# A change to a kernel

A Trainium2 kernel in raw Bass. Each change is traced through the code before it is run; then its result is given, and at the end why.

## The inputs

From the reference program:

~~~python
D_MODEL = 1024
BATCH = 1
SEQ = 512
DEPTH = 2
CHUNK = 64
MEM_LEN = 256
N_MIXERS = 2
N_A = (DEPTH + 1) // 2
N_B = DEPTH // 2
D_LRU = D_MODEL // 2
LRU_BLOCKS = 8
LRU_BLK = D_LRU // LRU_BLOCKS
CONV_WIDTH = 4
LRU_C = 8.0
FOX_HEADS = 8
FOX_HD = 64
FOX_WIDTH = FOX_HEADS * FOX_HD
Q_BLOCK = 128
XA_HEADS = 4
XA_HD = 128
XA_WIDTH = XA_HEADS * XA_HD
D_FF = 4 * D_MODEL
EPS = 1e-6
NEG_INF = -1e30
D_RWKV = D_MODEL // 2
HEAD_SIZE = 64
N_HEADS = D_RWKV // HEAD_SIZE
D_DECAY_LORA = max(32, int(round(1.8 * D_MODEL ** 0.5 / 32)) * 32)
D_AAA_LORA = max(32, int(round(1.8 * D_MODEL ** 0.5 / 32)) * 32)
D_MV_LORA = max(32, int(round(0.7 * D_MODEL ** 0.5 / 32)) * 32)
D_GATE_LORA = max(32, int(round(0.6 * D_MODEL ** 0.8 / 32)) * 32)
D_POOL = D_MODEL // 2
POOL_WINDOWS = (2, 4, 8, 16)
N_POOL_GROUPS = len(POOL_WINDOWS)
POOL_GROUP = D_POOL // N_POOL_GROUPS
D_FF_2 = ((8 * D_MODEL // 3 + 255) // 256) * 256
N_IN = N_SHIFT + D_POOL + 2 * D_MODEL
def setup_inputs(seed=0):
    out = dict(first_inputs(seed))
    for name, value in second_inputs(seed + 1).items():
        if name != "x":
            out[name + "_2"] = value
    return out
def setup_inputs(seed=0):
    import zlib
    import numpy as np
    out = dict(_drawn_inputs(seed))
    spreads = {}
    factors = {'norm_mem': 8.0,
     'xa_q_gain': 8.0,
     'xa_k_gain': 8.0,
     'b_rgate': 8.0,
     'b_igate': 8.0,
     'fox_q_gain': 8.0,
     'fox_k_gain': 8.0,
     'norm1_g_2': 3.423,
     'v_down_2': 5.148,
     'mu_v_2': 8.0,
     'w_up_2': 8.0,
     'a0_2': 8.0,
     'a_up_2': 3.713,
     'v0_2': 41.435,
     'v_up_2': 5.525,
     'k_k_2': 35.336,
     'k_a_2': 5.481,
     'r_k_2': 2.855,
     'lnx_g_2': 7.761,
     'lnx_b_2': 64.0,
     'pool_scale_2': 5.754,
     'norm2_g_2': 7.276}
    for name, (base, spread) in spreads.items():
        noise = np.random.default_rng([zlib.crc32(name.encode()), seed]).standard_normal(out[name].shape)
        drawn = base * np.exp(spread * noise) if base else spread * noise
        out[name] = __import__('jax').numpy.asarray(drawn.astype(out[name].dtype))
    for name, factor in factors.items():
        out[name] = (out[name] * factor).astype(out[name].dtype)
    return out
~~~

## The kernel

This version passes the check below. Parts that the changes do not touch are left out, as marked.

~~~python
from contextlib import ExitStack
import concourse.bass as bass
from concourse import mybir
F32 = mybir.dt.float32
F32R = mybir.dt.float32r
ALU = mybir.AluOpType
ACT = mybir.ActivationFunctionType
AX = mybir.AxisListType
P = 128
D = 1024
T = 512
KT = D // P
NT = T // P
MEM = 256
# ... lines 15 to 17 left out
FOX_H = 8
# ... lines 19 to 21 left out
SLAB = 256
# ... lines 23 to 29 left out
ADA_COLS = 192
N_MOD = 6 * D
# ... lines 32 to 56 left out
class Plan:
    def __init__(self):
        self.job = {}
        self.slab = {}
# ... lines 61 to 63 left out
    def add(self, *key):
        assert key not in self.job, key
        self.job[key] = self.n
        self.n += 1
    def slab_jobs(self, name, layer, s, blocks):
        self.slab[name, layer, s] = len(self.last)
# ... lines 70 to 72 left out
    def lin(self, name, layer, slabs, blocks=2):
        for s in range(slabs):
            self.slab_jobs(name, layer, s, blocks)
    def mixed(self, name, layer, slabs, blocks, other, other_layer, first):
        for s in range(slabs):
            self.slab_jobs(name, layer, s, blocks)
            if s == 0:
                for i in range(4):
                    self.add(other, other_layer, first + i)
# ... lines 82 to 89 left out
    def walk(self):
# ... lines 91 to 96 left out
        for l in range(2):
            self.add("ms", 2 * l)
# ... lines 99 to 119 stand in the diff
            self.add("ms", 2 * l + 1)
# ... lines 121 to 129 stand in the diff
                self.lin("vl", l, 1, 1)
            self.slab_jobs("r2", l, 0, 2)
# ... lines 132 to 197 left out
    def mark(self, ins):
        self.n += 1
        ins.then_inc(self.sem, 1)
# ... lines 201 to 203 left out
    def settle(self):
        self.eng.wait_ge(self.sem, self.n)
def program(nc, d, out):
    plan = Plan()
    J = plan.job
    VEC = vector_rows()
    ctx = ExitStack()
    with ctx:
# ... lines 212 to 221 left out
        vec = sb("vec", [P, 3 * P])
# ... lines 223 to 225 left out
        mean_128 = sb("mean_128", [P, P])
        mean_64 = sb("mean_64", [P, P])
        sum_64 = sb("sum_64", [P, P])
        ones = sb("ones", [P, 8])
# ... lines 230 to 239 left out
        mod = sb("mod", [P, 2, 48])
        gmod = sb("gmod", [P, 4, 8])
# ... lines 242 to 244 left out
        gq8 = sb("gq8", [P, 2])
# ... lines 246 to 251 left out
        ho = sb("ho", [P, 2 * KT * T])
        e = ExitStack()
        mh = sb("mh", [P, KT, T], F32R, e)
        ml = sb("ml", [P, KT, T], F32R, e)
        e.close()
        mo = sb("mo", [P, 2 * KT * T])
        REST = 16 * 1024
        rest = sb("rest", [P, REST])
        def carve(buf, off, *shape):
            n = 1
            for x in shape:
                n *= x
            assert off + n <= buf.shape[1], (off, shape)
            v = buf[:, off:off + n]
            names = "abcd"[:len(shape)]
            if len(shape) == 1:
                return v
            return v.rearrange(f"p ({' '.join(names)}) -> p {' '.join(names)}",
                               **{k: s for k, s in zip(names, shape)})
        B = 4 * T
# ... lines 272 to 285 left out
        ada_acc = carve(rest, B + 9 * T + 2 * KT * ADA_COLS, N_MOD)
        mK = [carve(rest, B, 4, MEM), carve(rest, 0, 4, MEM)]
        mV = [carve(rest, B + 2 * T, MT_, T), carve(rest, 2 * T, MT_, T)]
        XQ = carve(rest, B + 4 * T, 4, T)
        o = B + 8 * T
        U = carve(rest, o, 4, T + 3)
        G = carve(rest, o + B + 12, 4, T)
        UC = carve(rest, o + 2 * B + 12, 4, T)
        WR = carve(rest, o + 3 * B + 12, 4, P)
        WI = carve(rest, o + 3 * B + 12 + T, 4, P)
        RB = carve(ho, 0, 4, T)
        IB = carve(ho, B, 4, T)
        DB = carve(ho, 2 * B, 4, T)
# ... lines 299 to 311 stand in the diff
        GL = carve(rest, o, 2, T)
        ST = carve(rest, o + 2 * T, 3, 4, HD)
# ... lines 314 to 333 left out
        mixed = [K2[:, t, :] for t in range(4)] + [A2[:, t, :] for t in range(4)]
# ... lines 335 to 337 left out
        def S(name):
            if name not in made:
                made[name] = ctx.enter_context(nc.semaphore(name))
            return made[name]
# ... lines 342 to 347 left out
        s_aug = S("decay_rows_landed")
# ... lines 349 to 357 left out
        ada_done = S("ada_done")
        block = ctx.enter_context(nc.Block())
        def V(name, i=0, rows=P):
            c = VEC[name][0] + i
            return vec[0:rows, c:c + 1]
        def bank(job):
            return psum[:, job % BANKS, :]
        def half(x):
            return x[:, None, :]
        def ready(eng, job, more=0):
            eng.wait_ge(written, job + 1 + more)
        def evacuated(eng, job, more=0):
            eng.wait_ge(bank_read[job % BANKS], job // BANKS + 1 + more)
# ... lines 371 to 384 left out
        def _(sp):
            sp.dma_start(x_tok, d["x"][0].rearrange("(t p) f -> p t f", p=P)).then_inc(s_x, 16)
            sp.dma_start(mem_tok, d["mem"][0].rearrange("(t p) f -> p t f", p=P)).then_inc(s_mem, 16)
            def cols(w):
                return w.rearrange("(k p) n -> p k n", p=P)
            def slab(g, src, K=KT, n=SLAB, more=0):
                if g >= 2:
                    sp.wait_ge(raw_used, g - 1 + more)
                sp.dma_start(raw[:, g % 2, 0:K, 0:n], src).then_inc(landed[g % 2], 16)
            def lin(name, layer, w, col, slabs=2):
                for s in range(slabs):
                    slab(plan.slab[name, layer, s], cols(w)[:, :, col + s * SLAB:col + (s + 1) * SLAB])
            for l in range(2):
# ... lines 398 to 412 stand in the diff
                    for i in range(4):
                        slab(g0 + i, cols(d["w_mlp_in"][l])[:, :, bass.ds(c * D + i * SLAB, SLAB)], more=8 * c)
# ... lines 415 to 453 left out
            sp.wait_ge(s_out, 16 * NT)
        @block.gpsimd
        def _(pool):
# ... lines 457 to 504 left out
            pool.sem_inc(hid_done, 2)
            pool.sem_inc(ada_done, 16)
            per = N_MOD // ADA_COLS // CHUNKS1
            for l in range(2):
                if l:
# ... lines 510 to 515 stand in the diff
                for c in loop(pool, CHUNKS1):
                    for s in range(per):
                        pool.wait_ge(ada_done, 8 * (n0 + s) + 8 + c * (8 * per))
# ... lines 519 to 531 left out
        def _(act):
            q = Seq(act, S("act_seq"))
            def hi(g, c=0, slabs=0, last=None, jobs=0):
                if g >= len(plan.last):
                    return
                act.wait_ge(landed[g % 2], 16 * (g // 2 + 1) + 8 * slabs * c)
                if g >= 2:
                    act.wait_ge(written, (plan.last[g - 2] if last is None else last) + 1 + jobs * c)
                act.activation(whi[:, g % 2, :, :], raw[:, g % 2, :, :], ACT.Copy).then_inc(hi_done, 1)
            def free(ins, job):
                ins.then_inc(bank_read[job % BANKS], 1)
            def evac(name, layer, dest, slabs=range(2), n=T, func=ACT.Copy):
                for s in slabs:
                    hi(plan.slab[name, layer, s] + 1)
                    for b in range(2):
                        j = J[name, layer, s, b]
                        ready(act, j)
                        free(act.activation(dest(2 * s + b), bank(j)[:, 0:n], func), j)
            def evac_tokens(name, layer, dest, tiles, slabs=range(2)):
                for s in slabs:
                    hi(plan.slab[name, layer, s] + 1)
                    for b in range(tiles):
                        j = J[name, layer, s, b]
                        ready(act, j)
                        free(act.activation(dest[:, b, s * SLAB:(s + 1) * SLAB], bank(j)[:, 0:SLAB], ACT.Copy), j)
# ... lines 557 to 571 left out
            def squares(sq, tiles):
                for i, x in enumerate(tiles):
                    act.activation(sq[:, i, :], x, ACT.Square).then_inc(S("head_sq"), 1)
            def roots(rs, l, first, n=T):
                for i in range(4):
                    j = J["hn", l, first + i]
# ... lines 578 to 584 stand in the diff
                            ready(act, J[name + "_t", l, i - 2])
                        for s, (dst, src, scale) in enumerate(parts(i)):
# ... lines 587 to 590 left out
                    if 1 <= i <= units:
                        j = J[name + "_t", l, i - 1]
                        ready(act, j)
                        if i >= 3:
# ... lines 595 to 604 stand in the diff
                act.dma_start(vrows[c % P:c % P + n, c // P, :], src).then_inc(s_vec, 16)
# ... lines 606 to 637 left out
            act.activation(cact[:, :], vec[:, VEC["c_2"][0]:VEC["c_2"][0] + 8], ACT.Silu).then_inc(S("c_act"), 1)
# ... lines 639 to 652 left out
            for l in range(2):
                norm_squares(2 * l)
                if l == 0:
                    for i in range(4):
                        evacuated(act, J["memT", i])
                    for m in range(2):
                        for t in range(KT):
                            act.activation(mh[:, t, m * MEM:(m + 1) * MEM], memT[:, t, :], ACT.Copy,
                                           scale=V("norm_mem", 8 * m + t)).then_inc(S("mem_hi"), 1)
                norm_root(2 * l)
                norm_hi(2 * l)
                if l == 0:
# ... lines 665 to 667 left out
                    squares(m_sq, [mK[0][:, t, :] for t in range(4)])
                    evac_tokens("memv", 0, mV[0], MT_, [0])
# ... lines 670 to 729 stand in the diff
                    def fox_o(i, p):
                        h, t = i // NT, i % NT
# ... lines 732 to 734 left out
                def xa_parts(i):
                    b = bank(J["xa_s", l, i])
                    return [(a_p[:, i % 2, s * MEM:(s + 1) * MEM], b[:, s * MEM:(s + 1) * MEM], float(P) ** -0.5)
# ... lines 738 to 743 stand in the diff
                norm_root(2 * l + 1)
                norm_hi(2 * l + 1)
                g0, j0, n0 = plan.slab["up", (l, 0), 0], J["up", (l, 0), 0, 0], 32 * l
                for c in loop(act, CHUNKS1):
                    for i in range(8):
                        hi(g0 + i + 1, c, 8, j0 + 2 * i - 1, 16)
                        for b in range(2) if i < 4 else ():
# ... lines 751 to 755 left out
                            act.activation(mh[:, m, :], f_t[:, m % 2, :], ACT.Square).then_inc(hid_hi, 1)
            for l in range(2):
# ... lines 758 to 870 left out
                def gated(i, g0, j0, n0, c):
# ... lines 872 to 878 left out
                    for b in range(2):
                        m, j = 2 * i + b, j0 + 4 * i + 2 + b
                        evacuated(act, j, 3 * c)
                        act.activation(mh[:, m, :], f_v[:, m % 2, :], ACT.Copy).then_inc(hid_hi, 1)
# ... lines 883 to 900 left out
        def _(dve):
            q = Seq(dve, S("dve_seq"))
            def free(ins, job):
                ins.then_inc(bank_read[job % BANKS], 1)
            def f32(x):
                return x.bitcast(F32)
            def lo(g, more=0):
                if g >= len(plan.last):
                    return
                dve.wait_ge(hi_done, g + 1 + more)
                dve.tensor_tensor(wlo[:, g % 2, :, :], raw[:, g % 2, :, :], f32(whi[:, g % 2, :, :]), ALU.subtract)\
                   .then_inc(raw_used, 1)
            def lows(name, layer, slabs):
                for s in slabs if type(slabs) is list else range(slabs):
                    lo(plan.slab[name, layer, s] + 1)
            def norm(ni, gain, shift=None, between=None):
# ... lines 917 to 928 left out
                for t in range(KT + 1):
                    if t < KT:
                        if 3 <= t and ni < 8:
                            dve.wait_ge(S("norm_lo"), 8 * ni + t - 2)
                        if ni < 8:
                            dst = n_val[:, t % 3, :]
                        else:
                            dst = o_val[:, t, :]
                        dve.scalar_tensor_tensor(dst, xT[:, t, :], gain(t), n_rstd, ALU.mult, ALU.mult)\
                           .then_inc(S("norm_val"), 1)
                    if t >= 1 and ni < 8:
                        s = t - 1
                        dve.wait_ge(S("norm_hi"), 8 * ni + s + 1)
                        if shift:
                            b = mod[:, shift[0], shift[1] + s:shift[1] + s + 1]
                            dve.scalar_tensor_tensor(hl[:, s, :], n_val[:, s % 3, :], b, f32(hh[:, s, :]),
                                                     ALU.add, ALU.subtract).then_inc(S("norm_lo"), 1)
# ... lines 946 to 948 left out
            def head_norm(rs, l, first, i, parts, n=T):
                evacuated(dve, J["hn", l, first + i])
                q.mark(dve.reciprocal(rs[:, i, 0:n], rs[:, i, 0:n]))
                q.settle()
                for out, x, gain, r in parts:
                    ins = dve.scalar_tensor_tensor(out, x, gain, rs[r, i, 0:n], ALU.mult, ALU.mult)
                ins.then_inc(S("head_done"), 1)
            every = slice(0, P)
            def softplus_tail(x, e, s, u, p, dst, scale):
# ... lines 958 to 972 left out
                q.settle()
# ... lines 974 to 981 stand in the diff
                        c = 2 * (i % 2)
                        ready(dve, j)
                        src = bank(j)[:, 0:parts * n].rearrange("p (a n) -> p a n", a=parts)
# ... lines 985 to 990 left out
                    if 1 <= i <= units:
# ... lines 992 to 996 left out
                        for s in range(parts):
# ... lines 998 to 1007 stand in the diff
                    free(dve.tensor_tensor(xT[:, t, :], xT[:, t, :], bank(j), ALU.add), j)
# ... lines 1009 to 1023 left out
            dve.tensor_tensor(tiny[:, 2, 0:4], tiny[:, 4, 0:4], vec[:, c:c + 4], ALU.max).then_inc(S("lam_abs"), 1)
# ... lines 1025 to 1033 left out
            for l in range(2):
                def mem_lo():
                    for m in range(2):
                        for t in range(KT):
                            ms = slice(m * MEM, (m + 1) * MEM)
                            dve.wait_ge(S("mem_hi"), 8 * m + t + 1)
                            dve.scalar_tensor_tensor(ml[:, t, ms], memT[:, t, :], V("norm_mem", 8 * m + t),
                                                     f32(mh[:, t, ms]), ALU.mult, ALU.subtract).then_inc(S("mem_lo"), 1)
                def x_tiles(t):
                    return [(XQ[:, t, :], XQ[:, t, :], V("xa_q_gain", l), every)]
# ... lines 1044 to 1060 stand in the diff
                            q.mark(dve.tensor_scalar(UC[:, t, :], U[:, t, 0:T], V("conv_w", t), V("conv_b", t), ALU.mult, ALU.add))
                        for j in range(1, 4):
                            q.settle()
                            for t in ts:
                                ins = dve.scalar_tensor_tensor(UC[:, t, :], U[:, t, j:j + T], V("conv_w", 4 * j + t),
                                                               UC[:, t, :], ALU.mult, ALU.add)
                                if j < 3:
# ... lines 1068 to 1099 stand in the diff
                        dve.memset(x[HD:HD + 2, :, :], 1.0).then_inc(S("decay_rows_one"), 1)
# ... lines 1101 to 1136 stand in the diff
                        at = (slice(a, a + HD), h // 2, slice(t * P, (t + 1) * P))
                        return ml[at], mh[at], p[a:a + HD, 0:P]
                    attention("fox", l, 4 * FOX_H, 8, lambda i: (1, P * (i % NT + 1)), 1.0, None, fox_o)
                def xa_o(i, p):
# ... lines 1141 to 1146 stand in the diff
                        j = J["wo", l, s, b]
# ... lines 1148 to 1153 left out
                for c in loop(dve, CHUNKS1):
                    for i in range(8):
# ... lines 1156 to 1158 left out
                        for k in range(KT):
# ... lines 1160 to 1162 left out
                            else:
                                dve.wait_ge(ada_done, a0 + 8 * i + k + 64 * c)
                                ins = dve.scalar_tensor_tensor(acc, w, cact[:, k:k + 1], acc, ALU.mult, ALU.add)
                            ins.then_inc(ada_done, 1)
                        for b in range(2):
                            m, j = 2 * i + b, j0 + 2 * i + b
                            if i < 4:
# ... lines 1170 to 1175 left out
                                dve.tensor_tensor(ml[:, m, :], f_v[:, m % 2, :], f32(mh[:, m, :]), ALU.subtract)\
                                   .then_inc(hid_done, 1)
# ... lines 1178 to 1195 stand in the diff
                    shifted[0] += 1
                    dve.wait_ge(S("shift_own"), SHIFT_TILES * l + shifted[0])
# ... lines 1198 to 1219 left out
                dve.tensor_tensor(SG, C2, SG, ALU.subtract).then_inc(S("cum_decay"), 1)
                before_tiles(1, "k2", 1, K2)
                evacuated(dve, J["k2", l, 1, 1])
                for t in range(4):
                    dve.tensor_scalar(KK[:, t, :], K2[:, t, :], V("k_k_2", 4 * l + t), None, ALU.mult).then_inc(S("kk_raw"), 1)
# ... lines 1225 to 1236 left out
                dve.sem_inc(S("kk_done"), 1)
# ... lines 1238 to 1387 left out
                        dve.tensor_tensor(mixed[2 * p + b], BON[:, b, :], BON[:, 2 + b, :], ALU.add).then_inc(S("mixed"), 1)
# ... lines 1389 to 1398 left out
                def gated(i, g0, j0, n0, c):
# ... lines 1400 to 1407 left out
                    for b in range(2):
                        m = 2 * i + b
                        dve.wait_ge(hid_hi, n0 + m + 1 + 8 * c)
                        dve.tensor_tensor(ml[:, m, :], f_v[:, m % 2, :], f32(mh[:, m, :]), ALU.subtract).then_inc(hid_done, 1)
# ... lines 1412 to 1436 left out
        def _(pe):
            todo = [0]
            def start(*key, c=0, jobs=0):
                j = J[key]
                assert j == todo[0], (key, j, todo)
                todo[0] += 1
                if j >= BANKS:
                    pe.wait_ge(bank_read[j % BANKS], j // BANKS + (jobs // BANKS) * c)
                return bank(j)
            def done(ins):
                ins.then_inc(written, 1)
# ... lines 1448 to 1451 left out
            def linear(name, layer, s, operand, K=KT, blocks=2, n=T, before=None, c=0, slabs=0, jobs=0):
                g = plan.slab[name, layer, s]
                pe.wait_ge(raw_used, g + 1 + slabs * c)
                xh, xl = operand
                for b in range(blocks):
                    p = start(name, layer, s, b, c=c, jobs=jobs)
                    for k in range(K):
                        if before and b == 0:
                            before(k)
                        w = (slice(0, P), g % 2, k, slice(b * P, (b + 1) * P))
                        ins = three(p[:, 0:n], whi[w], wlo[w], xh[:, k, 0:n], xl[:, k, 0:n], k == 0, k == K - 1)
                    done(ins)
            def linear_tokens(name, layer, s, operand, tiles):
# ... lines 1465 to 1480 left out
            def normed(ni):
                return lambda k: pe.wait_ge(S("norm_lo"), 8 * ni + k + 1)
            def head_means(l, first, m, sq, n=T):
                for i in range(4):
# ... lines 1485 to 1490 stand in the diff
                        done(scores(i, start(name + "_s", l, i)))
                    if 1 <= i <= units:
                        pe.wait_ge(S("att_probs"), base + i)
# ... lines 1494 to 1510 left out
            for i in range(4):
# ... lines 1512 to 1515 left out
                        ins = pe.transpose(p[:, a:a + P], mem_tok[:, s, (2 * i + t) * P:(2 * i + t + 1) * P], ident[:, :])
                done(ins)
# ... lines 1518 to 1523 stand in the diff
                    for s in range(2):
                        linear("memk", 0, s, mem_operand[0], n=MEM)
# ... lines 1526 to 1559 stand in the diff
                        n = P * (t + 1)
                        a = HD + 2
                        pe.matmul(p[:, 0:n], qaug[0:a, hd, t * P:(t + 1) * P], kaug[0:a, hd, 0:n], start=True, stop=False)
# ... lines 1563 to 1575 left out
                pe.wait_ge(S("head_done"), 8 if l == 0 else 24)
# ... lines 1577 to 1594 left out
                def mixer_out(k):
                    if k >= 4:
                        evacuated(pe, J["xa_o", l, 2 * (k - 4) + 1])
                    elif l == 0:
                        pe.wait_ge(S("lru_lo"), 1)
# ... lines 1600 to 1605 left out
                for c in loop(pe, CHUNKS1):
                    for s in range(4):
                        linear("up", (l, 0), s, h, before=normed(2 * l + 1) if s == 0 else None, c=c, slabs=8, jobs=16)
                    for s in range(4):
# ... lines 1610 to 1622 stand in the diff
                    linear("vl", l, 0, h, blocks=1)
# ... lines 1624 to 1652 left out
                for m in range(NT):
# ... lines 1654 to 1679 left out
                    pe.wait_ge(S("inv_start"), 4 * (NT * l + m) + 4)
# ... lines 1681 to 1840 left out
~~~

## The check

Each version is built for the chip and then run in the instruction-level simulator with its race detector on. The run must end, and the outputs must be finite and agree with the reference within bounds. A version can fail by a data race, a semaphore race, a deadlock, NaN or inf, wrong values, a read of memory that it has not written, or a refusal by the build. The simulator fills memory that was never written with NaN and refuses most reads of bytes that still belong to an earlier tile.

## Change 1, to the kernel above

~~~diff
--- before.py
+++ after.py
@@ -99,21 +99,21 @@
             if l == 0:
                 self.lin("memk", 0, 2)
                 self.mixed("memv", 0, 2, 2, "hn", 0, 0)
-                for name in ("u", "gate", "xq"):
-                    self.lin(name, l, 2)
+                self.lin("u", 0, 2)
+                self.lin("xq", 0, 2)
+                self.mixed("gate", 0, 2, 2, "hn", 0, 4)
                 for t in range(4):
                     self.add("rgate", t)
                     self.add("igate", t)
-                self.mixed("memk", 1, 2, 2, "hn", 0, 4)
+                self.lin("memk", 1, 2)
                 self.lin("memv", 1, 2)
             else:
-                self.mixed("q", l, 2, 2, "hn", 1, 0)
-                self.mixed("k", l, 2, 2, "hn", 1, 4)
-                self.mixed("v", l, 2, 4, "hn", 1, 8)
+                self.add("mod", 0)
                 self.lin("f", l, 1, 1)
-                self.lin("xq", l, 2)
-                for i in range(4):
-                    self.add("hn", l, 12 + i)
+                self.mixed("xq", l, 2, 2, "hn", 1, 0)
+                self.mixed("q", l, 2, 2, "hn", 1, 4)
+                self.mixed("k", l, 2, 2, "hn", 1, 8)
+                self.mixed("v", l, 2, 4, "hn", 1, 12)
                 self.attend("fox", l, 4 * FOX_H)
             self.attend("xa", l, 2 * XA_H)
             self.lin("wo", l, 4)
@@ -121,9 +121,10 @@
             for c in range(CHUNKS1):
                 self.lin("up", (l, c), 4)
                 self.lin("down", (l, c), 4)
-            self.add("mod", l)
         for l in range(2):
             self.add("ms", 4 + 2 * l)
+            if l == 0:
+                self.add("mod", 1)
             self.lin("lat", l, 1)
             self.lin("gl1", l, 1, 1)
             if l:
@@ -299,13 +300,13 @@
         vtok = carve(rest, o, NT, T)
         qaug = carve(rest, o + B, FOX_H, T)
         kaug = carve(rest, o + B + FOX_H * T, FOX_H, T)
-        fbuf = carve(ho, 3 * B, 4, T)
+        fbuf = carve(rest, o, 4, T)
+        fwork = carve(rest, B + 4 * T, 2, T)
         a_p = carve(ho, 2 * B, 2, T)
         a_t = carve(ho, 2 * B + 2 * T, 2, T)
         m_sq = carve(rest, o + 3 * B + 12 + 2 * T, 4, MEM)
         m_rs = carve(rest, o + 3 * B + 12 + 4 * T, 4, MEM)
-        x_sq = carve(ho, 3 * B, 4, T)
-        x_rs = carve(rest, o + 3 * B + 12 + 2 * T, 4, T)
+        x_sq = carve(rest, o + 3 * B + 12 + 2 * T, 4, T)
         h_sq, h_rs, qraw, kraw = (carve(mo, i * B, 4, T) for i in range(4))
         R2, K2, A2, KK, BON = (carve(rest, (1 + i) * B, 4, T) for i in range(5))
         o = 6 * B
@@ -398,15 +399,15 @@
                 if l == 0:
                     lin("memk", 0, d["w_mem_kv"][0], 0)
                     lin("memv", 0, d["w_mem_kv"][0], T)
-                    for i, name in enumerate(("u", "gate", "xq")):
+                    for i, name in ((0, "u"), (2, "xq"), (1, "gate")):
                         lin(name, l, d["w_in_a"][0], i * T)
                     lin("memk", 1, d["w_mem_kv"][1], 0)
                     lin("memv", 1, d["w_mem_kv"][1], T)
                 else:
+                    slab(plan.slab["f", l, 0], cols(d["w_in_b"][0])[:, :, 3 * T:3 * T + P], n=P)
+                    lin("xq", l, d["w_in_b"][0], 3 * T + FOX_H)
                     for i, name in enumerate(("q", "k", "v")):
                         lin(name, l, d["w_in_b"][0], i * T)
-                    slab(plan.slab["f", l, 0], cols(d["w_in_b"][0])[:, :, 3 * T:3 * T + P], n=P)
-                    lin("xq", l, d["w_in_b"][0], 3 * T + FOX_H)
                 lin("wo", l, d["w_out"][l], 0, 4)
                 g0 = plan.slab["up", (l, 0), 0]
                 for c in loop(sp, CHUNKS1):
@@ -510,6 +511,13 @@
                     pool.wait_ge(S("decay_rows"), 2)
                     pool.dma_start(qaug[HD:HD + 1, :, :], fbuf[0:FOX_H, 0, :]).then_inc(s_aug, 16)
                     pool.dma_start(kaug[HD + 1:HD + 2, :, :], fbuf[0:FOX_H, 1, :]).then_inc(s_aug, 16)
+                else:
+                    pool.wait_ge(S("lru_a"), 1)
+                    pool.tensor_tensor(DB, RB, RB, ALU.mult).then_inc(S("lru_a2"), 1)
+                    evacuated(pool, J["igate", 3])
+                    pool.tensor_tensor(IB, IB, UC, ALU.mult).then_inc(S("lru_iu"), 1)
+                    pool.wait_ge(S("lru_scan"), 4)
+                    pool.tensor_tensor(UC, UC, G, ALU.mult).then_inc(S("lru_y"), 1)
                 ready(pool, J["ms", 2 * l + 1])
                 w = d["ada_w_2"][l].rearrange("(k p) n -> p k n", p=P)
                 n0 = l * CHUNKS1 * per
@@ -578,7 +586,7 @@
                     ready(act, j)
                     free(act.activation(rs[:, i, :], bank(j)[:, 0:n], ACT.Sqrt, bias=epst[:, 0:1]), j)
             def attention(name, l, units, base, parts, cols, o):
-                for i in range(units + 2):
+                for i in range(units + 3):
                     if i < units:
                         act.wait_ge(S("att_max"), base + i + 1)
                         if i >= 2:
@@ -595,10 +603,10 @@
                             ready(act, J[name + "_o", l, i - 3])
                         n = cols(i - 1)
                         free(act.activation(a_t[:, (i - 1) % 2, 0:n], bank(j)[:, 0:n], ACT.Copy), j)
-                    if i >= 2:
-                        j = J[name + "_o", l, i - 2]
+                    if i >= 3:
+                        j = J[name + "_o", l, i - 3]
                         ready(act, j)
-                        dst, src = o(i - 2, bank(j))
+                        dst, src = o(i - 3, bank(j))
                         act.activation(dst, src, ACT.Copy).then_inc(S("att_hi"), 1)
             def rows(name, src):
                 c, n = VEC[name]
@@ -670,60 +678,66 @@
                     roots(m_rs, 0, 0, MEM)
                     evac_tokens("memv", 0, mV[0], MT_, [1])
                     evac("u", l, lambda t: U[:, t, 3:T + 3])
-                    evac("gate", l, lambda t: G[:, t, :], func=ACT.Gelu_apprx_tanh)
                     evac("xq", l, lambda t: XQ[:, t, :])
+                    for i in range(4):
+                        evacuated(act, J["xq", l, i // 2, i % 2])
+                    act.wait_ge(S("head_done"), 4)
+                    squares(x_sq, [XQ[:, t, :] for t in range(4)])
+                    evac("gate", l, lambda t: G[:, t, :], [0], func=ACT.Gelu_apprx_tanh)
+                    hi(plan.slab["gate", l, 1] + 1)
+                    roots(x_sq, 0, 4)
+                    for b in range(2):
+                        j = J["gate", l, 1, b]
+                        ready(act, j)
+                        free(act.activation(G[:, 2 + b, :], bank(j), ACT.Gelu_apprx_tanh), j)
                     for t in range(4):
                         for dst, name, b in ((RB, "rgate", "b_rgate"), (IB, "igate", "b_igate")):
                             j = J[name, t]
                             ready(act, j)
                             free(act.activation(dst[:, t, :], bank(j), ACT.Sigmoid, bias=V(b, t)), j)
-                    for i in range(4):
-                        evacuated(act, J["xq", l, i // 2, i % 2])
-                    squares(x_sq, [XQ[:, t, :] for t in range(4)])
                     act.wait_ge(S("lru_loga"), 4)
                     act.activation(U[:, :, 0:T], RB, ACT.Tanh, scale=-1.0).then_inc(S("lru_tanh"), 1)
                     act.wait_ge(S("lru_tanh"), 1)
                     act.activation(RB, RB, ACT.Exp).then_inc(S("lru_a"), 1)
                     evac("memk", 1, lambda t: mK[1][:, t, :], [0], MEM)
-                    roots(x_rs, 0, 4)
                     act.wait_ge(S("lru_1ma2"), 1)
                     act.activation(U[:, :, 0:T], U[:, :, 0:T], ACT.Sqrt).then_inc(S("lru_root"), 1)
                     evac("memk", 1, lambda t: mK[1][:, t, :], [1], MEM)
                     evac_tokens("memv", 1, mV[1], MT_)
-                    act.wait_ge(S("lru_y"), 1)
-                    act.activation(mh[:, 0:4, :], UC, ACT.Copy).then_inc(S("lru_hi"), 1)
                 else:
                     for i in range(4):
                         evacuated(act, J["memk", 1, i // 2, i % 2])
                     squares(h_sq[:, :, 0:MEM], [mK[1][:, t, :] for t in range(4)])
-                    evac("q", l, lambda t: qraw[:, t, :], [0])
-                    roots(h_rs[:, :, 0:MEM], l, 0, MEM)
-                    evac("q", l, lambda t: qraw[:, t, :], [1])
-                    for i in range(4):
-                        evacuated(act, J["q", l, i // 2, i % 2])
-                    squares(h_sq, [qraw[:, t, :] for t in range(4)])
-                    evac("k", l, lambda t: kraw[:, t, :], [0])
-                    act.wait_ge(S("head_done"), 8 + 4)
-                    roots(h_rs, l, 4)
-                    evac("k", l, lambda t: kraw[:, t, :], [1])
-                    for i in range(4):
-                        evacuated(act, J["k", l, i // 2, i % 2])
-                    squares(h_sq, [kraw[:, t, :] for t in range(4)])
-                    evac_tokens("v", l, vtok, NT, [0])
-                    act.wait_ge(S("head_done"), 8 + 8)
-                    roots(h_rs, l, 8)
-                    evac_tokens("v", l, vtok, NT, [1])
                     hi(plan.slab["f", l, 0] + 1)
-                    evac("xq", l, lambda t: XQ[:, t, :])
-                    for i in range(4):
-                        evacuated(act, J["xq", l, i // 2, i % 2])
-                    squares(h_sq, [XQ[:, t, :] for t in range(4)])
-                    act.wait_ge(S("head_done"), 8 + 12)
-                    roots(h_rs, l, 12)
                     act.wait_ge(S("forget_x"), 1)
                     q.mark(act.activation(fbuf[0:FOX_H, 1, :], fbuf[0:FOX_H, 0, :], ACT.Abs))
                     q.settle()
                     act.activation(fbuf[0:FOX_H, 1, :], fbuf[0:FOX_H, 1, :], ACT.Exp, scale=-1.0).then_inc(S("forget_exp"), 1)
+                    dst = {"q": lambda t: qraw[:, t, :], "k": lambda t: kraw[:, t, :], "xq": lambda t: XQ[:, t, :]}
+                    first, n = 0, MEM
+                    act.wait_ge(S("forget_end"), 1)
+                    for name in ("xq", "q", "k", "v"):
+                        if name == "v":
+                            act.wait_ge(s_aug, 32)
+                            evac_tokens("v", l, vtok, NT, [0])
+                        else:
+                            evac(name, l, dst[name], [0])
+                        if first:
+                            act.wait_ge(S("head_done"), 8 + first)
+                        hi(plan.slab[name, l, 1] + 1)
+                        roots(h_rs[:, :, 0:n], l, first, n)
+                        first, n = first + 4, T
+                        for b in range(4 if name == "v" else 2):
+                            j = J[name, l, 1, b]
+                            ready(act, j)
+                            if name == "v":
+                                free(act.activation(vtok[:, b, SLAB:2 * SLAB], bank(j)[:, 0:SLAB], ACT.Copy), j)
+                            else:
+                                free(act.activation(dst[name](2 + b), bank(j), ACT.Copy), j)
+                        if name != "v":
+                            for i in range(4):
+                                evacuated(act, J[name, l, i // 2, i % 2])
+                            squares(h_sq, [dst[name](t) for t in range(4)])
                     def fox_parts(i):
                         n = P * (i % NT + 1)
                         return [(a_p[:, i % 2, 0:n], bank(J["fox_s", 1, i])[:, 0:n], 1.0)]
@@ -738,6 +752,9 @@
                             for s in range(2)]
                 attention("xa", l, 2 * XA_H, 40 * l, xa_parts, lambda i: T,
                           lambda i, p: (mh[:, 4 + i // 2, (i % 2) * MEM:(i % 2 + 1) * MEM], p[:, 0:MEM]))
+                if l == 0:
+                    act.wait_ge(S("lru_y"), 1)
+                    act.activation(mh[:, 0:4, :], UC, ACT.Copy).then_inc(S("lru_hi"), 1)
                 for s in range(4):
                     hi(plan.slab["wo", l, s] + 1)
                 norm_squares(2 * l + 1)
@@ -974,8 +991,19 @@
                 ins = dve.scalar_tensor_tensor(dst, p, 2.0 * scale, u, ALU.mult, ALU.add)
                 q.mark(ins)
                 q.settle()
+            def adaln(l):
+                j = J["mod", l]
+                ready(dve, j)
+                c = VEC["ada_b_2"][0] + 48 * l
+                free(dve.tensor_tensor(mod[:, l, :], bank(j)[:, 0:48], vec[:, c:c + 48], ALU.add), j)
+                evacuated(dve, j)
+                for i, name in enumerate(("norm1_g_2", "norm2_g_2")):
+                    c = VEC[name][0] + 8 * l
+                    q.mark(dve.scalar_tensor_tensor(gmod[:, 2 * l + i, :], mod[:, l, 8 + 24 * i:16 + 24 * i], 1.0,
+                                                    vec[:, c:c + 8], ALU.add, ALU.mult))
+                q.settle()
             def attention(name, l, units, base, width, scale, probs, o):
-                for i in range(units + 2):
+                for i in range(units + 3):
                     if i < units:
                         j = J[name + "_s", l, i]
                         parts, n = width(i)
@@ -998,10 +1026,10 @@
                             x = a_p[:, (i - 1) % 2, s * n:(s + 1) * n]
                             ins = dve.tensor_scalar(x, x, stat[:, 2, c + s:c + s + 1], None, ALU.mult)
                         ins.then_inc(S("att_probs"), 1)
-                    if i >= 2:
-                        j = J[name + "_o", l, i - 2]
-                        dve.wait_ge(S("att_hi"), base + i - 1)
-                        low, high, src = o(i - 2, bank(j))
+                    if i >= 3:
+                        j = J[name + "_o", l, i - 3]
+                        dve.wait_ge(S("att_hi"), base + i - 2)
+                        low, high, src = o(i - 3, bank(j))
                         free(dve.tensor_tensor(low, src, f32(high), ALU.subtract), j)
             def add_x(j, t, gate=None):
                 if gate is None:
@@ -1044,17 +1072,19 @@
                 def mem_tiles(t):
                     return [(mK[l][:, t, :], mK[l][:, t, :], V("xa_k_gain", l), every)]
                 norm(2 * l, lambda t: V("norm_mix", 8 * l + t), between=mem_lo if l == 0 else None)
+                if l == 1:
+                    adaln(0)
                 if l == 0:
                     lows("memk", 0, 2)
-                    lows("memv", 0, 1)
-                    for t in range(4):
-                        head_norm(m_rs, 0, 0, t, mem_tiles(t), MEM)
-                    lows("memv", 0, [1])
+                    lows("memv", 0, 2)
                     q.mark(dve.memset(U[:, :, 0:3], 0.0))
-                    lows("u", l, 2)
+                    for s in range(2):
+                        lows("u", l, [s])
+                        for t in (2 * s, 2 * s + 1):
+                            head_norm(m_rs, 0, 0, t, mem_tiles(t), MEM)
                     q.settle()
                     for s in range(2):
-                        lows("gate", l, [s])
+                        lows("xq", l, [s])
                         ts = (2 * s, 2 * s + 1)
                         for t in ts:
                             evacuated(dve, J["u", l, t // 2, t % 2])
@@ -1068,32 +1098,27 @@
                                     q.mark(ins)
                                 else:
                                     ins.then_inc(S("conv"), 1)
-                    lows("xq", l, 2)
+                    lows("gate", l, 2)
+                    for t in range(2):
+                        head_norm(x_sq, 0, 4, t, x_tiles(t))
                     for t in range(4):
                         evacuated(dve, J["rgate", t])
                         dve.tensor_scalar(RB[:, t, :], RB[:, t, :], nsp[:, t:t + 1], None, ALU.mult).then_inc(S("lru_loga"), 1)
                     lows("memk", 1, [0])
-                    dve.wait_ge(S("lru_a"), 1)
-                    q.mark(dve.tensor_tensor(DB, RB, RB, ALU.mult))
-                    q.settle()
+                    dve.wait_ge(S("lru_a2"), 1)
                     dve.scalar_tensor_tensor(U[:, :, 0:T], DB, 1.0, U[:, :, 0:T], ALU.add, ALU.mult).then_inc(S("lru_1ma2"), 1)
-                    evacuated(dve, J["igate", 3])
-                    q.mark(dve.tensor_tensor(IB, IB, UC, ALU.mult))
                     lows("memk", 1, [1])
-                    for t in range(4):
-                        head_norm(x_rs, 0, 4, t, x_tiles(t))
+                    head_norm(x_sq, 0, 4, 2, x_tiles(2))
                     lows("memv", 1, [0])
-                    q.settle()
+                    head_norm(x_sq, 0, 4, 3, x_tiles(3))
                     dve.wait_ge(S("lru_root"), 1)
+                    dve.wait_ge(S("lru_iu"), 1)
                     q.mark(dve.tensor_tensor(IB, IB, U[:, :, 0:T], ALU.mult))
                     lows("memv", 1, [1])
                     q.settle()
                     for t in range(4):
-                        q.mark(dve.tensor_tensor_scan(UC[:, t, :], RB[:, t, :], IB[:, t, :], 0.0, ALU.mult, ALU.add))
-                    q.settle()
-                    dve.tensor_tensor(UC, UC, G, ALU.mult).then_inc(S("lru_y"), 1)
-                    dve.wait_ge(S("lru_hi"), 1)
-                    dve.tensor_tensor(ml[:, 0:4, :], UC, f32(mh[:, 0:4, :]), ALU.subtract).then_inc(S("lru_lo"), 1)
+                        dve.tensor_tensor_scan(UC[:, t, :], RB[:, t, :], IB[:, t, :], 0.0, ALU.mult, ALU.add)\
+                           .then_inc(S("lru_scan"), 1)
                 else:
                     ready(dve, J["mod", 0])
                     for x in (qaug, kaug):
@@ -1101,36 +1126,30 @@
                     def pair(raw_, out, gain, t):
                         return [(out[0:HD, 2 * t + i, :], raw_[HD * i:HD * i + HD, t, :], gain[HD * i:HD * i + HD, :],
                                  slice(HD * i, HD * i + HD)) for i in range(2)]
-                    lows("q", l, [0])
-                    for t in range(4):
-                        head_norm(h_rs, l, 0, t, mem_tiles(t), MEM)
-                    lows("q", l, [1])
-                    lows("k", l, [0])
-                    for t in range(4):
-                        head_norm(h_rs, l, 4, t, pair(qraw, qaug, gq8[:, 0:1], t))
-                    lows("k", l, [1])
-                    lows("v", l, [0])
-                    for t in range(4):
-                        head_norm(h_rs, l, 8, t, pair(kraw, kaug, V("fox_k_gain"), t))
-                    lows("v", l, [1])
                     lows("f", l, 1)
-                    lows("xq", l, 1)
                     j = J["f", l, 0, 0]
                     ready(dve, j)
-                    ready(dve, J["xq", l, 1, 1])
-                    lo(plan.slab["xq", l, 1] + 1)
                     dve.tensor_scalar(fbuf[0:FOX_H, 0, :], bank(j)[0:FOX_H, :], V("b_forget", 0, FOX_H), -1.0,
                                       ALU.add, ALU.mult).then_inc(S("forget_x"), 1)
                     dve.wait_ge(S("forget_x"), 1)
                     free(dve.memset(fbuf[0:FOX_H, 3, :], 1.0), j)
+                    lows("xq", l, [0])
                     dve.wait_ge(S("forget_exp"), 1)
                     f = [fbuf[0:FOX_H, i, :] for i in range(4)]
-                    softplus_tail(f[0], f[1], f[2], a_p[0:FOX_H, 0, :], a_p[0:FOX_H, 1, :], f[1], 1.0)
+                    softplus_tail(f[0], f[1], f[2], fwork[0:FOX_H, 0, :], fwork[0:FOX_H, 1, :], f[1], 1.0)
                     dve.tensor_tensor_scan(f[0], f[3], f[1], 0.0, ALU.mult, ALU.subtract).then_inc(S("decay_rows"), 1)
                     dve.wait_ge(S("decay_rows"), 1)
                     dve.tensor_scalar(f[1], f[0], -1.0, None, ALU.mult).then_inc(S("decay_rows"), 1)
-                    for t in range(4):
-                        head_norm(h_rs, l, 12, t, x_tiles(t))
+                    dve.sem_inc(S("forget_end"), 1)
+                    groups = [mem_tiles, x_tiles, lambda t: pair(qraw, qaug, gq8[:, 0:1], t),
+                              lambda t: pair(kraw, kaug, V("fox_k_gain"), t)]
+                    steps = [("xq", 1), ("q", 0), ("q", 1), ("k", 0), ("k", 1), ("v", 0), ("v", 1)]
+                    for i, (name, s) in enumerate(steps):
+                        lows(name, l, [s])
+                        g = i // 2
+                        ts = (0, 1) if i % 2 == 0 else (2, 3)
+                        for t in ts if i < 6 else range(4):
+                            head_norm(h_rs, l, 4 * g, t, groups[g](t), T if g else MEM)
                     def fox_o(i, p):
                         h, t = i // NT, i % NT
                         a = HD * (h % 2)
@@ -1141,6 +1160,9 @@
                     at = (slice(0, P), 4 + i // 2, slice((i % 2) * MEM, (i % 2 + 1) * MEM))
                     return ml[at], mh[at], p[:, 0:MEM]
                 attention("xa", l, 2 * XA_H, 40 * l, lambda i: (2, MEM), float(P) ** -0.5, None, xa_o)
+                if l == 0:
+                    dve.wait_ge(S("lru_hi"), 1)
+                    dve.tensor_tensor(ml[:, 0:4, :], UC, f32(mh[:, 0:4, :]), ALU.subtract).then_inc(S("lru_lo"), 1)
                 for s in range(4):
                     lo(plan.slab["wo", l, s] + 1)
                     for b in range(2):
@@ -1178,18 +1200,10 @@
                             else:
                                 ready(dve, j, 16 * c)
                                 add_x(j, m - 8)
-                j = J["mod", l]
-                ready(dve, j)
-                c = VEC["ada_b_2"][0] + 48 * l
-                free(dve.tensor_tensor(mod[:, l, :], bank(j)[:, 0:48], vec[:, c:c + 48], ALU.add), j)
-                evacuated(dve, j)
-                for i, name in enumerate(("norm1_g_2", "norm2_g_2")):
-                    c = VEC[name][0] + 8 * l
-                    q.mark(dve.scalar_tensor_tensor(gmod[:, 2 * l + i, :], mod[:, l, 8 + 24 * i:16 + 24 * i], 1.0,
-                                                    vec[:, c:c + 8], ALU.add, ALU.mult))
-            q.settle()
             for l in range(2):
                 norm(4 + 2 * l, lambda t: gmod[:, 2 * l, t:t + 1], (l, 0))
+                if l == 0:
+                    adaln(1)
                 shifted = [0]
                 def before_part(name, s, b, mu, dst, rows=P):
                     j = J[name, l, s, b]
@@ -1485,6 +1499,12 @@
                     pe.wait_ge(S("head_sq"), (8 if l else 0) + first + i + 1)
                     p = start("hn", l, first + i)
                     done(pe.matmul(p[:, 0:n], m[:, :], sq[:, i, 0:n], start=True, stop=True))
+            def adaln(l):
+                p = start("mod", l)
+                pe.wait_ge(ada_done, 256 * (l + 1) + 16)
+                for n in range(48):
+                    ins = pe.matmul(p[:, n:n + 1], ada_acc[:, n * P:(n + 1) * P], ones[:, 0:1], start=True, stop=True)
+                done(ins)
             def attention(name, l, units, base, scores, turn, values):
                 for i in range(units + 2):
                     if i < units:
@@ -1518,6 +1538,8 @@
             h, y = (hh, hl), (mh, ml)
             for l in range(2):
                 mean_square(2 * l)
+                if l == 1:
+                    adaln(0)
                 mem_operand = [(mh[:, :, m * MEM:(m + 1) * MEM], ml[:, :, m * MEM:(m + 1) * MEM]) for m in range(2)]
                 if l == 0:
                     pe.wait_ge(S("mem_lo"), 16)
@@ -1526,34 +1548,33 @@
                     linear_tokens("memv", 0, 0, mem_operand[0], MT_)
                     head_means(0, 0, mean_128, m_sq, MEM)
                     linear_tokens("memv", 0, 1, mem_operand[0], MT_)
-                    for name in ("u", "gate", "xq"):
+                    for name in ("u", "xq"):
                         for s in range(2):
                             linear(name, l, s, h, before=normed(0) if name == "u" and s == 0 else None)
+                    linear("gate", l, 0, h)
+                    head_means(0, 4, mean_128, x_sq)
+                    linear("gate", l, 1, h)
                     pe.wait_ge(S("conv"), 4)
                     pe.wait_ge(s_small, 256)
                     for t in range(4):
                         for name, w in (("rgate", WR), ("igate", WI)):
                             p = start(name, t)
                             done(pe.matmul(p, w[:, t, :], UC[:, t, :], start=True, stop=True))
-                    linear("memk", 1, 0, mem_operand[1], n=MEM)
-                    head_means(0, 4, mean_128, x_sq)
-                    linear("memk", 1, 1, mem_operand[1], n=MEM)
+                    for s in range(2):
+                        linear("memk", 1, s, mem_operand[1], n=MEM)
                     for s in range(2):
                         linear_tokens("memv", 1, s, mem_operand[1], MT_)
                 else:
-                    linear("q", l, 0, h, before=normed(2))
-                    head_means(l, 0, mean_128, h_sq, MEM)
-                    linear("q", l, 1, h)
-                    linear("k", l, 0, h)
-                    head_means(l, 4, mean_64, h_sq)
-                    linear("k", l, 1, h)
-                    linear_tokens("v", l, 0, h, NT)
-                    head_means(l, 8, mean_64, h_sq)
-                    linear_tokens("v", l, 1, h, NT)
-                    linear("f", l, 0, h, blocks=1)
-                    for s in range(2):
-                        linear("xq", l, s, h)
-                    head_means(l, 12, mean_128, h_sq)
+                    linear("f", l, 0, h, before=normed(2), blocks=1)
+                    means = [mean_128, mean_128, mean_64, mean_64]
+                    for g, name in enumerate(("xq", "q", "k", "v")):
+                        for s in range(2):
+                            if name == "v":
+                                linear_tokens("v", l, s, h, NT)
+                            else:
+                                linear(name, l, s, h)
+                            if s == 0:
+                                head_means(l, 4 * g, means[g], h_sq, T if g else MEM)
                     pe.wait_ge(s_aug, 32)
                     def fox_scores(i, p):
                         hd, t = i // NT, i % NT
@@ -1610,13 +1631,10 @@
                         linear("down", (l, 0), s, y, c=c, slabs=8, jobs=16,
                                before=(lambda k: pe.wait_ge(hid_done, n0 + k + 3 + 8 * c)) if s == 0 else None)
                 todo[0] += 16 * (CHUNKS1 - 1)
-                p = start("mod", l)
-                pe.wait_ge(ada_done, 256 * (l + 1) + 16)
-                for n in range(48):
-                    ins = pe.matmul(p[:, n:n + 1], ada_acc[:, n * P:(n + 1) * P], ones[:, 0:1], start=True, stop=True)
-                done(ins)
             for l in range(2):
                 mean_square(4 + 2 * l)
+                if l == 0:
+                    adaln(1)
                 linear("lat", l, 0, h, before=normed(4 + 2 * l))
                 linear("gl1", l, 0, h, blocks=1)
                 if l:
~~~

### Trace

1. Hunks in order.
 - Plan, l=0: order u, xq, gate; `hn` 4–7 now sit inside gate. Plan, l=1: `mod 0`, f, xq, q, k, v, each of the last four with four `hn` jobs. `mod 1` moves after `ms 4`.
 - Buffers: `fbuf` moves from `ho` to `rest` at `o`; new `fwork` at `rest[B+4T]`; `x_sq` moves into `rest` and doubles as the roots buffer.
 - SP: slab load order follows the plan.
 - Pool, l=0: three multiplies with `lru_a2`, `lru_iu`, `lru_y`.
 - ACT and DVE attention: output stage delayed from i-2 to i-3.
 - ACT layer bodies: new order of evacuations, roots and squares, and a wait on `forget_end`. `lru_hi` moves after xa.
 - DVE: `adaln`, new head_norm placement, forget block first, `lru_scan`, `lru_lo` after xa.
 - PE: `adaln` and the matching linear order.

2. Plan against PE for l=1. The plan gives `ms 2`, `mod 0`, f(1 block), xq0, hn 0–3, xq1, q0, hn 4–7, and so on. PE runs `mean_square(2 * l)`, `adaln(0)`, `linear("f", ...)`, then per name s=0, `head_means(l, 4 * g, ...)`, s=1. The `assert j == todo[0]` therefore holds. For l=0, u, xq, gate0, hn 4–7, gate1 agree as well.

3. Addresses of the moved buffers. T=512, B=2048, o=B+8T=6144. `fbuf` and `vtok` both occupy 6144–8192; `qaug` 8192–12288; `kaug` 12288–16384; `XQ` 4096–6144; `fwork` 4096–5120. `ada_acc` starts at B+9T+2·8·192 = 9728 and ends at 15872. All fit in REST = 16384.

4. Does `vtok` overwrite `fbuf` while the pool DMAs still read it? ACT executes `act.wait_ge(s_aug, 32)` before `evac_tokens("v", ...)`. Two DMAs add 16 each, so 32 means both have landed. That overlap is ordered.

5. Does delaying mod 0 let `qaug` destroy `ada_acc`? DVE keeps `ready(dve, J["mod", 0])` ahead of the memsets, and `adaln(0)` on DVE waits on the same job. PE has read `ada_acc` by then, so no overwrite.

6. Layer 0 pool operands are all SBUF: RB, DB, IB, UC, G. The Trainium skill bars GpSimd from PSUM, so on that point they are legal. `DB` waits `lru_a`; `IB*UC` waits the last igate evacuation; DVE waits `lru_iu` before `IB*U` and so before the scans overwrite UC. `UC*G` waits `lru_scan` 4, and all four scans add one each. G was written by ACT ahead of the Exp behind `lru_a`, on a queue that the skill's TensorE page calls strict FIFO.

7. `x_sq` in place: 13324–15372. ACT waits `head_done` 4 before writing it, so the mem-K norms are finished with `m_rs`. `roots(x_sq, 0, 4)` writes tile i only after job `hn` 4+i has read it. Head norms 0–3 run among u's lows, two after each, and DVE reaches them without anything that depends on xq squares.

8. Attention delay. With units=8, ACT and DVE run i=0..10; output unit 0 is handled at i=3 and unit 7 at i=10. Wait `att_hi >= base+i-2` is base+1 at i=3 and base+8 at i=10, matching ACT's increments. Counts close.

9. Slab conversion counts in l=1. Let F be the index of slab f; xq0=F+1, xq1=F+2, q0=F+3. ACT's `hi(g)` increments `hi_done` once; DVE's `lo(g)` does `dve.wait_ge(hi_done, g + 1 + more)`. The MLP loop of l=0 ends with `hi(g0 + i + 1, ...)` at i=7, which is slab F. So `hi_done` is F+1 on entry to l=1.

10. Is any surplus `hi` available? In l=0 each evacuation converts exactly the following slab: `evac("gate", ..., [0])` converts gate1, and `hi(plan.slab["gate", l, 1] + 1)` converts memk(1) slab 0. The four wo lines each convert one, and the MLP loop converts eight per chunk. The l=1 branch up to the forget block is printed without a gap, and its only call is `hi(plan.slab["f", l, 0] + 1)`, i.e. F+1. After it `hi_done` reaches F+2.

11. ACT next: `act.wait_ge(S("forget_x"), 1)`, Abs, `q.settle()`, Exp with `forget_exp`, then `act.wait_ge(S("forget_end"), 1)`. Only after that does `evac("xq", l, dst["xq"], [0])` call `hi(plan.slab["xq", l, 0] + 1)`, which is hi(F+2).

12. DVE in the same stretch: `lows("f", l, 1)` is lo(F+1), needing `hi_done` F+2: met by step 10. Then `ready(dve, j)` for f, met since PE needs only `raw_used` for F and `norm_lo`. `forget_x` is raised, its wait passes, the memset frees the bank.

13. DVE then executes `lows("xq", l, [0])`. `lows` computes `lo(plan.slab[name, layer, s] + 1)`, so this is lo(F+2), and it waits `hi_done >= F+3`. The value is F+2. The question is whether ACT can raise it before `forget_end`. `forget_end` is incremented only by `dve.sem_inc(S("forget_end"), 1)`, which stands on DVE after the `lows("xq", l, [0])` line, the softplus and both `decay_rows` instructions. ACT's hi(F+2) stands after its wait on `forget_end`. Each engine waits for an increment that the other issues later in its own program.

14. Can the off-by-one convention rescue it? The later list starts with `("xq", 1)`, which is lo(F+3)=q0, so the early call really is xq1 and not xq0. No other engine raises `hi_done` in the printed lines; it is attached only to `hi`'s activation on ACT. PE cannot help: it runs xq0 and the first head means, then waits for `raw_used` F+3, which is that same blocked `lo`. The cycle is closed and independent of timing.

15. Remaining places. `adaln(1)` on PE precedes `lat`, and on DVE follows norm(4), so later DVE writers wait for it; loads in `rest` by left-out lines cannot be followed. Nothing printed fails ahead of the cycle.

16. Weighing. The old order evacuated xq before ACT's forget steps; the new wait on `forget_end`, needed because `fwork` lies over XQ, sits before hi(F+2), while DVE demands hi(F+2) before finishing the forget chain. ACT stops at `forget_end` and DVE at `hi_done`, on every schedule, at the start of layer 1. The forecast is a deadlock.

Verdict before the run: it deadlocks (chance of passing: 3 in 100).

### Result

The version deadlocked.

~~~text
DeadlockException: Deadlock detected!
simulate(): machine quiescent with 17 timeline(s) still parked — deadlock:
  core 0 I-1613: parked on SemWait { wait: SyncWait { sync_type: semaphore, id: 154, ant_name: Some("forget_end"), wait_mode: sem_ge_imm, wait_value: Some(1), wait_reg: None }, receive_overhead_ns: 4 }
  core 0 I-170: parked on SemWait { wait: SyncWait { sync_type: semaphore, id: 113, ant_name: Some("raw_used"), wait_mode: sem_ge_imm, wait_value: Some(53), wait_reg: None }, receive_overhead_ns: 0 }
  core 0 I-4455: parked on SemWait { wait: SyncWait { sync_type: semaphore, id: 112, ant_name: Some("hi_done"), wait_mode: sem_ge_imm, wait_value: Some(53), wait_reg: None }, receive_overhead_ns: 7 }
[cut]
~~~

## Trying a fix

Step 13 found it: ACT parks at `forget_end` 1, DVE at `hi_done` 53, which is F+3 with F = 50. The early `lows("xq", l, [0])` set it off. A repair must let DVE raise `forget_end` first; moving that line adds no second conversion.

~~~diff
--- before.py
+++ after.py
@@ -1134,5 +1134,4 @@
                     dve.wait_ge(S("forget_x"), 1)
                     free(dve.memset(fbuf[0:FOX_H, 3, :], 1.0), j)
-                    lows("xq", l, [0])
                     dve.wait_ge(S("forget_exp"), 1)
                     f = [fbuf[0:FOX_H, i, :] for i in range(4)]
@@ -1142,4 +1141,5 @@
                     dve.tensor_scalar(f[1], f[0], -1.0, None, ALU.mult).then_inc(S("decay_rows"), 1)
                     dve.sem_inc(S("forget_end"), 1)
+                    lows("xq", l, [0])
                     groups = [mem_tiles, x_tiles, lambda t: pair(qraw, qaug, gq8[:, 0:1], t),
                               lambda t: pair(kraw, kaug, V("fox_k_gain"), t)]
~~~

DVE now needs only `forget_exp` to reach `forget_end`, and ACT raises that before its wait. ACT then makes the 53rd conversion, DVE answers with `raw_used` 53, and xq1 can run. Each slab is still converted once, and the later `hi`/`lo` pairs and `head_done` counts of 12, 16 and 20 close. The risk is a second fault in layer 1 or in the late `adaln(1)`, where left-out lines may reuse `rest`; that is the smaller weight. Chance of passing: 80 in 100.

The patched version failed with a data race.

~~~text
RaceCondition: Single-core race (core 0)
WRITE(rest) without proper synchronization with prior op READ(rest) which is PE instruction #3103, but this WRITE is only synchronized with PE instructions through #3003.
Prior Instruction I-10177 :  PE Matmult wait:S[bank_read4]>=24 out=[dt.float32@psum_set+2048:[[4096, 128], [1, 128]]] in=[dt.float32@rest_set+12288:[[16384, 66], [1, 128]], dt.float32@rest_set+8192:[[16384, 66], [1, 128]]] start_tensor_calc=True stop_tensor_calc=False tile_size=(128, 128) tile_position=(0, 0) 
[cut]
~~~

### A second try, on top of the first

The first fault is gone; one that it hid now shows. PE #3103 reads `rest` at 8192 and 12288 over 66 partitions: the first fox score, from `qaug` and `kaug`. The message is cut before the write. If `linear_tokens` issues three matmuls for each tile and k, v slab 1 is #3007 to #3102 and `hn` 12 is #3003, so the write is likely `head_norm` of k tile 0 into `kaug`, after `evacuated` on that job. Before the fox scores PE waits only for `s_aug` 32. Previously the forget chain followed the q and k norms on DVE, so that count implied them; change 1 put it first. PE needs `head_done` 24: 8 from layer 0, 16 here. The xa scores already wait for 24, so the slip stands only at fox.

~~~diff
--- before.py
+++ after.py
@@ -1577,4 +1577,5 @@
                                 head_means(l, 4 * g, means[g], h_sq, T if g else MEM)
                     pe.wait_ge(s_aug, 32)
+                    pe.wait_ge(S("head_done"), 24)
                     def fox_scores(i, p):
                         hd, t = i // NT, i % NT
~~~

Increment 24 comes from the fourth k tile on DVE, in order after every q and k norm, so all of `qaug` and `kaug` is written before PE reads. No deadlock follows: those norms need ACT's roots of `hn` 12 to 15 and PE jobs issued before the wait. `vtok` stays ordered by ACT's attention evacuations. What remains is the unrun tail, above all `adaln(1)` against left-out writes to `rest`. Chance of passing: 82 in 100.

The patched version passed the check.

The runs confirm both faults and both cures; the patched version was not run on a chip. It gives up converting xq slab 1 ahead of the forget chain. Two uses of "only" are too strong. DVE also waits for its own `decay_rows` and `q.settle()` before `forget_end`, and PE's `start` also waits for `bank_read`. The first try's "must" is also too strong: ACT could instead make the conversion hi(F+2) ahead of its wait on `forget_end`. That the racing write is the norm of k tile 0 is inferred, since the message is cut before the write and the body of `linear_tokens` is left out; the pass with the wait for 24 agrees with it. The wait for 24 covers all four k tiles, where the first score reads one.

## Why change 1 failed

Two rules decide the case, both from the code and the runs. When two engines each wait for an increment that the other issues only after its own wait, neither increment can come. Before the change ACT converted and evacuated xq ahead of its forget steps and had no `forget_end` wait, so neither engine held the other.

A count raised by a compute instruction, also when a DMA issued behind a wait for it passes it on, orders a reader behind the compute that the producer issued up to that instruction, and behind nothing that the producer issues later. `s_aug` covered the q and k norms while DVE ran them before the decay rows. Once the forget block came first, the same 32 covered the decay rows and what stood before them, but none of those norms, and the tile norms needed their own count, `head_done`.

A chip would likewise hang on the first fault (not run), since the Trainium skill's page on hangs names unsatisfiable semaphore waits as a cause.

The trace in hindsight. The forecast of a deadlock was right. Step 13 decided it, on the counts of steps 9 to 12. The "only" in step 12 leaves out the `bank_read` wait in PE's `start`, which was met, since DVE got past f. The entry value of `hi_done` in step 9 rested on left-out lines, and the message is consistent with it.

The trace missed a second fault behind the cycle. Step 4 checked `s_aug` for `vtok` against `fbuf`, but no step asked whether PE's `pe.wait_ge(s_aug, 32)` still covered the k head norms, which DVE now issues after the decay rows. The first patched run raced there. Step 15 left the loads in `rest` open; the patched version ran to the end with no race reported on them.

To carry over. When a change adds a wait on one engine ahead of a slab conversion and reorders the other engine's stream, write out which conversion each `lo` and `hi` call makes, including the `+ 1`, and check that the awaited increment is not issued behind a wait for that same conversion. Then, for each block moved earlier, list the waits on its semaphores and ask what work they used to cover because the block came after it.
